# A change to a kernel

A Trainium2 kernel in raw Bass. Each change is traced through the code before it is run; then its result is given, and at the end why.

## The inputs

From the reference program:

~~~python
D_MODEL = 1024
BATCH = 1
SEQ = 1024
DEPTH = 1
CONV_WIDTH = D_MODEL // 2
RWKV_WIDTH = D_MODEL - CONV_WIDTH
RWKV_HEAD = 64
RWKV_HEADS = RWKV_WIDTH // RWKV_HEAD
CONV_K = 31
DECAY_LORA = 64
A_LORA = 64
GATE_LORA = 160
D_FF = 2816
FFN_CONV_K = 3
N_RWKV_IN = 3 * RWKV_WIDTH + DECAY_LORA + A_LORA + GATE_LORA
N_IN = 2 * CONV_WIDTH + N_RWKV_IN
RWKV_SPLITS = (RWKV_WIDTH, 2 * RWKV_WIDTH, 3 * RWKV_WIDTH,
               3 * RWKV_WIDTH + DECAY_LORA, 3 * RWKV_WIDTH + DECAY_LORA + A_LORA)
RMS_EPS = 1e-6
LN_EPS = 1e-5
LNX_EPS = 64e-5
DEPTH_2 = 2
HEAD_DIM = 64
ATTN_WIDTH = D_MODEL
N_Q_HEADS = ATTN_WIDTH // HEAD_DIM
N_KV_HEADS = N_Q_HEADS // 4
Q_PER_KV = N_Q_HEADS // N_KV_HEADS
KV_WIDTH = N_KV_HEADS * HEAD_DIM
WINDOW = 128
ATTN_BLOCK = 128
D_INNER = D_MODEL
SSM_HEAD_DIM = 64
N_SSM_HEADS = D_INNER // SSM_HEAD_DIM
N_SSM_GROUPS = 2
SSM_HEADS_PER_GROUP = N_SSM_HEADS // N_SSM_GROUPS
D_STATE = 128
CONV_WIDTH_2 = 4
CHUNK = 128
RMS_EPS_2 = 1e-5
def setup_inputs(seed=0):
    out = dict(first_inputs(seed))
    for name, value in second_inputs(seed + 1).items():
        if name != "x":
            out[name + "_2"] = value
    return out
def setup_inputs(seed=0):
    import zlib
    import numpy as np
    out = dict(_drawn_inputs(seed))
    spreads = {}
    factors = {'mix_post_g': 3.131,
     'conv_dw_b': 6.601,
     'conv_ln_g': 3.947,
     'conv_ln_b': 8.0,
     'w2': 4.409,
     'k_k': 4.347,
     'k_a': 3.777,
     'lnx_g': 5.781,
     'lnx_b': 8.0,
     'ffn_pre_g': 2.762,
     'ffn_post_g': 3.897,
     'ffn_dw_b': 6.919,
     'conv_b_2': 5.768,
     'd_skip_2': 2.752,
     'ssm_norm_w_2': 8.0,
     'sinks_2': 5.386}
    for name, (base, spread) in spreads.items():
        noise = np.random.default_rng([zlib.crc32(name.encode()), seed]).standard_normal(out[name].shape)
        drawn = base * np.exp(spread * noise) if base else spread * noise
        out[name] = __import__('jax').numpy.asarray(drawn.astype(out[name].dtype))
    for name, factor in factors.items():
        out[name] = (out[name] * factor).astype(out[name].dtype)
    return out
~~~

## The kernel

This version passes the check below. Parts that the changes do not touch are left out, as marked.

~~~python
from collections import namedtuple
from contextlib import ExitStack
import numpy as np
import concourse.bass as bass
from concourse import mybir
F32 = mybir.dt.float32
F32R = mybir.dt.float32r
ACT = mybir.ActivationFunctionType
ALU = mybir.AluOpType
AX = mybir.AxisListType.X
P = 128
T = 1024
D = 1024
TT = T // P
KT = D // P
# ... lines 16 to 20 left out
HD = 64
# ... lines 22 to 33 left out
DI = 1024
SH = DI // HD
SG = 2
# ... lines 37 to 68 left out
    block = (r // BLK) == (n // BLK)
# ... lines 70 to 85 left out
def alloc(m, ctx, name, shape, dtype=F32):
    m.tensors += 1
    return ctx.enter_context(m.nc.sbuf_tensor(f"{name}_sb{m.tensors}", shape, dtype))
# ... lines 89 to 92 left out
    def __init__(self, nc, t):
        self.nc, self.t = nc, t
        self.ctx = ExitStack()
        self.tensors = 0
        self.phases = 0
        self.used = []
# ... lines 99 to 101 left out
    m.PS = m.ctx.enter_context(nc.psum_tensor("PS", [P, 8, 512], F32))
    m.cols = sb("cols", [P, NCOLS])
# ... lines 104 to 106 left out
    m.small = sb("small", [P, 64])
    m.silu_c = sb("silu_c", [P, KT])
    m.HT = None
    m.col = lambda name, k=0, n=1: m.cols[:, COLS[name][0] + k:COLS[name][0] + k + n]
    m.const = lambda name: m.consts[:, CONSTS[name][0]:CONSTS[name][0] + CONSTS[name][1]]
    return m
class Chain:
    def __init__(self, eng, sem):
        self.eng, self.sem, self.n = eng, sem, 0
    def __call__(self, ins):
        self.n += 1
        ins.then_inc(self.sem, 1)
        self.eng.wait_ge(self.sem, self.n)
def phase(m, names):
    m.phases += 1
    handles = [m.nc.alloc_semaphore(f"{n}_{m.phases}") for n in names.split()]
    m.used += handles
    return namedtuple("Signals", names)(*handles)
# ... lines 125 to 130 left out
    def __init__(self, m, s, sub, slots, bank, row):
        self.m, self.s, self.sub, self.slots, self.bank, self.row = m, s, sub, slots, bank, row
        self.k_in = [s.k_in0, s.k_in1, s.k_in2, s.k_in3, s.k_in4, s.k_in5, s.k_in6, s.k_in7]
    def load(self, sp, k):
        at = 3 * D * self.sub
# ... lines 136 to 144 left out
    def move(self, act):
        act.wait_ge(self.s.rows, 1)
        self.m.nc.scalar.copy(self.row, self.m.PS[:, self.bank, :]).then_inc(self.s.rows_out, 1)
# ... lines 148 to 156 left out
        both = m.small[:, 32:32 + 2 * KT]
        turned = m.PS[:, self.bank, :].rearrange("p (c g a) -> p g c a", c=4, g=4)[:, :, :, 0]
# ... lines 159 to 166 left out
def bank2(m, b, rows=P):
    return m.PS[0:rows, 2 * b:2 * b + 2, :].rearrange("p a b -> p (a b)")
# ... lines 169 to 171 left out
    def __init__(self, m, src, norm, HH, HL, X, ev, ada_room=None):
        self.m, self.src, self.norm, self.HH, self.HL = m, src, norm, HH, HL
        self.X, self.ev = X, ev.rearrange("p (a b) -> p a b", a=2)
        self.s = s = phase(m, self.signals + (self.ada_signals if ada_room else ""))
        self.x_in = [s.in0, s.in1, s.in2, s.in3, s.in4, s.in5, s.in6, s.in7]
        self.ada = AdaRows(m, s, norm, ada_room[:-1], KT - 1, ada_room[-1]) if ada_room else None
        self.rstd, self.eps = m.small[:, TT:2 * TT], m.small[:, 2 * TT:2 * TT + 1]
        self.sums = m.small[:, 0:TT]
# ... lines 180 to 184 left out
    def sync(self, sp, first_weights=None):
# ... lines 186 to 276 left out
def half_product(m, pe, WH, WL, HH, HL, bank, half, ready=None):
# ... lines 278 to 285 left out
    nc, t, PS = m.nc, m.t, m.PS
# ... lines 287 to 294 left out
        block = ctx.enter_context(nc.Block())
# ... lines 296 to 303 left out
        rows = width
# ... lines 305 to 307 left out
        pair = lambda n: n % 4
# ... lines 309 to 421 left out
    nc, t, PS = m.nc, m.t, m.PS
    QW = 2 * P
    SLOTS = 3
    with ExitStack() as ctx:
        SQ = alloc(m, ctx, "squares", [P, 2, T])
# ... lines 427 to 438 left out
        block = ctx.enter_context(nc.Block())
        R = lambda q: RKQ[:, q]
        K = lambda q: RKQ[:, CT + q]
        Q = lambda q: RKQ[:, 2 * CT + q]
        eps = m.small[:, 0:1]
        both = m.small[:, 32:32 + 2 * KT]
        rows = lambda g: slice(32 * g, 32 * g + 32)
        part = lambda g: slice(QW * g, QW * (g + 1))
        pair = lambda n: PS[:, 2 * n:2 * n + 2, :].rearrange("p a b -> p (a b)")
        wide = lambda n: PS[:, 2 * n:2 * n + 2, :]
# ... lines 449 to 477 left out
            def spread(n, q, src, sem, count):
                pick = m.const("headpick")[:, q * P:(q + 1) * P]
                for a in range(2):
                    for b in range(2):
                        g = 2 * b + a
                        last = pe.matmul(PS[:, 2 * n + b, part(a)], pick[rows(g)], src[rows(g)], start=True, stop=True)
                    last.then_inc(sem, 1)
                    if a == 0:
                        pe.wait_ge(sem, count)
# ... lines 487 to 583 left out
            def square(q):
                if q >= 2:
                    act.wait_ge(s.ss, q - 1)
                nc.scalar.activation(SQ[:, q % 2], K(q), ACT.Square, scale=m.col("k_k", q)).then_inc(s.sq, 1)
# ... lines 588 to 591 left out
            def exps(q):
                act.wait_ge(s.scan, q + 1)
                act.wait_ge(s.kmod, min(q + 3, CT))
                if q >= 2:
                    act.wait_ge(s.ex_done, q - 1)
                nc.scalar.activation(EX[:, q % 2, 0], CS[:, q], ACT.Exp, scale=DECAY).then_inc(s.ex, 1)
                nc.scalar.activation(EX[:, q % 2, 1], CS[:, q], ACT.Exp, scale=-DECAY).then_inc(s.ex, 1)
# ... lines 599 to 642 left out
        def _(pool):
            pool.wait_ge(s.lnc, 1)
            for q in range(CT):
                nc.gpsimd.tensor_tensor(MIX[:, q], MIX[:, q], LB[:], ALU.subtract).then_inc(s.centred, 1)
# ... lines 647 to 721 left out
    nc, t, PS = m.nc, m.t, m.PS
# ... lines 723 to 731 left out
        S = alloc(m, ctx, "state", [P, 3, CT, HD])
        st = alloc(m, ctx, "stats", [P, 2, 4, RH])
# ... lines 734 to 742 left out
        block = ctx.enter_context(nc.Block())
        state = lambda k, c: S[:, (2 * k + c) % 3]
# ... lines 745 to 759 left out
        plan = []
# ... lines 761 to 778 left out
        plan = [step for _, step in sorted(plan, key=lambda step: round(step[0], 3))]
        count, filled, emptied, before, last_in, done = {"act": 0, "dve": 0}, {}, {}, {}, {}, 0
        for k, g, name, eng, banks in plan:
# ... lines 782 to 793 left out
        def empty(eng, key):
            who, n = emptied[key]
            eng.wait_ge(s.act if who == "act" else s.dve, n)
        every = [(f, par, 4 * par + f, 2 * f + par) for f in range(CT) for par in range(2)]
        half = lambda c: slice(c * CH, (c + 1) * CH)
# ... lines 799 to 801 left out
        def _(sp):
            sp.dma_start(LNX[:, 0], t.lnx_g.to_broadcast([P, CW])).then_inc(s.rows_in, 16)
            sp.dma_start(LNX[:, 1], t.lnx_b.to_broadcast([P, CW])).then_inc(s.rows_in, 16)
# ... lines 805 to 959 left out
            def square(k):
                empty(act, (k, k % 2, "Y"))
                nc.scalar.activation(Y2k(k), Yk(k), ACT.Square).then_inc(s.squared, 1)
            def root(k):
                act.wait_ge(s.varied, k + 1)
                nc.scalar.activation(st[:, k % 2, 1], st[:, k % 2, 1], ACT.Sqrt, scale=1.0 / HD, bias=m.small[:, 0:1]
                                     ).then_inc(s.rooted, 1)
# ... lines 967 to 1118 left out
    nc, t, PS = m.nc, m.t, m.PS
# ... lines 1120 to 1125 left out
        tmp = alloc(m, ctx, "scaled", [P, 2, D])
# ... lines 1127 to 1129 left out
        block = ctx.enter_context(nc.Block())
        ss, rstd, eps = m.small[:, 0:TT], m.small[:, TT:2 * TT], m.small[:, 2 * TT:2 * TT + 1]
        G = TT // 2
# ... lines 1133 to 1225 left out
    nc, t, PS = m.nc, m.t, m.PS
# ... lines 1227 to 1233 left out
        block = ctx.enter_context(nc.Block())
# ... lines 1235 to 1313 left out
def down_projection(m, MID, GM, src, dst, ahead):
    nc, t, PS = m.nc, m.t, m.PS
    SLOTS, LAST = 5, 4
    with ExitStack() as ctx:
# ... lines 1318 to 1323 left out
        X = MID[:, 0:TT]
# ... lines 1325 to 1327 left out
        block = ctx.enter_context(nc.Block())
        ss, base, rstd, eps = (m.small[:, 2 * i * TT:2 * (i + 1) * TT] for i in range(4))
        eps = eps[:, 0:1]
# ... lines 1331 to 1347 left out
        def _(pool):
            for i in range(len(steps)):
                pool.wait_ge(raw_in[i % 2], 16 * (i // 2 + 1))
                if i >= SLOTS:
                    pool.wait_ge(s.used, i - SLOTS + 1)
                nc.gpsimd.tensor_copy(WH[:, i % SLOTS], RAW[:, i % 2]).then_inc(s.whigh, 1)
                pool.wait_ge(s.whigh, i + 1)
                nc.gpsimd.tensor_tensor(WL[:, i % SLOTS], RAW[:, i % 2], WH[:, i % SLOTS], ALU.subtract
                                        ).then_inc(s.split, 1)
# ... lines 1357 to 1385 left out
        def _(act):
# ... lines 1387 to 1410 left out
            for k in range(TT):
# ... lines 1412 to 1416 left out
                nc.scalar.activation(rstd[:, k:k + 1], ss[:, TT + k:TT + k + 1], ACT.Sqrt, scale=1.0 / D,
                                     bias=base[:, k:k + 1]).then_inc(s.rooted, 1)
# ... lines 1419 to 1439 left out
class Ahead:
    def __init__(self, m, raw, layer, w, at):
        self.raw = raw
        self.src = w[:, at:at + P].rearrange("(k p) n -> p k n", p=P)
        self.ahead_in = m.nc.alloc_semaphore(f"ahead_in_{layer}")
    def load(self, sp):
        sp.dma_start(self.raw, self.src).then_inc(self.ahead_in, 16)
class TurnedIn:
    def __init__(self, m, HH, HL):
        self.m, self.HH, self.HL = m, HH, HL
        self.s = phase(m, "turned high low")
    def at(self, n):
        return slice(None), n % KT, slice(n // KT * NH, (n // KT + 1) * NH)
    def tensor(self, pe, half):
        m, s = self.m, self.s
        for n in range(half * KT, half * KT + KT):
# ... lines 1456 to 1461 left out
            last.then_inc(s.turned, 1)
    def ready(self, pe, half, k):
        pe.wait_ge(self.s.low, half * KT + k + 1)
    def scalar(self, act):
        for n in range(2 * KT):
            act.wait_ge(self.s.turned, n + 1)
            self.m.nc.scalar.copy(self.HH[self.at(n)], self.m.PS[:, n % 4, :]).then_inc(self.s.high, 1)
    def vector(self, dve):
        for n in range(2 * KT):
            dve.wait_ge(self.s.high, n + 1)
# ... lines 1472 to 1483 stand in the diff
        sp.dma_start(self.rows[:, 1], self.a_log.to_broadcast([P, SH])).then_inc(self.s.par_in, 16)
    def scalar_raw(self, act):
        s, nc = self.s, self.m.nc
        act.wait_ge(s.par_in, 32)
        nc.scalar.activation(self.rows[:, 1], self.rows[:, 1], ACT.Exp).then_inc(s.e, 1)
        act.wait_ge(s.ab, 1)
        nc.scalar.activation(self.tmp[:, 0], self.DT[:], ACT.Abs).then_inc(s.e, 1)
        act.wait_ge(s.e, 2)
        nc.scalar.activation(self.tmp[:, 1], self.tmp[:, 0], ACT.Exp, scale=-1.0).then_inc(s.e, 1)
    def scalar_sums(self, act):
        s, nc = self.s, self.m.nc
        act.wait_ge(s.sums, 1)
        nc.scalar.activation(self.EI[:], self.sums, ACT.Exp).then_inc(s.ex, 1)
        nc.scalar.mul(self.NA[:], self.sums, -1.0).then_inc(s.acs, 1)
    def scalar_ends(self, act):
        s, nc = self.s, self.m.nc
        act.wait_ge(s.last, 1)
# ... lines 1501 to 1506 stand in the diff
        ax, e, sv, z, poly = (self.tmp[:, i] for i in range(5))
        by_head = lambda ap: ap.rearrange("p (c h) -> p c h", h=SH)
        every = lambda row: row.unsqueeze(1).to_broadcast([P, TT, SH])
        dve.wait_ge(s.par_in, 32)
        v.tensor_tensor(by_head(self.DT[:]), by_head(self.DT[:]), every(self.rows[:, 0]), ALU.add).then_inc(s.ab, 1)
        dve.wait_ge(s.e, 3)
        do(v.tensor_scalar(sv, e, 2.0, None, ALU.add))
        do(v.reciprocal(sv, sv))
        do(v.tensor_tensor(sv, sv, e, ALU.mult))
        do(v.tensor_tensor(z, sv, sv, ALU.mult))
# ... lines 1517 to 1521 left out
        do(v.scalar_tensor_tensor(out=self.DT[:], in0=self.DT[:], scalar=0.0, in1=poly, op0=ALU.max, op1=ALU.add))
        do(v.scalar_tensor_tensor(out=by_head(self.DA[:]), in0=by_head(self.DT[:]), scalar=-1.0,
                                  in1=every(self.rows[:, 1]), op0=ALU.mult, op1=ALU.mult))
        dve.wait_ge(s.acs, 1)
        dve.wait_ge(s.last, 1)
        dve.wait_ge(s.ex, 2)
        v.tensor_tensor(self.DE[:], self.ends, self.NA[:], ALU.add).then_inc(s.ex, 1)
    def tensor_sums(self, pe):
        pe.wait_ge(self.s.chain, 5 + 2 * 7 + 3)
        pe.matmul(self.sums, self.m.const("tri"), self.DA[:], start=True, stop=True).then_inc(self.s.sums, 1)
# ... lines 1532 to 1537 stand in the diff
    with ExitStack() as ctx:
        KH = alloc(m, ctx, "k", [P, 4, T])
        V = alloc(m, ctx, "v", [P, TT, KVW])
# ... lines 1541 to 1543 left out
        ST = alloc(m, ctx, "staged", [P, 2, T])
# ... lines 1545 to 1556 left out
        block = ctx.enter_context(nc.Block())
# ... lines 1558 to 1573 left out
        before = {job: sum(o[0] in ("xbc", "zs") for o in staged[:j] if slot[o] == slot[job])
# ... lines 1575 to 1582 left out
        pair = lambda n: 2 + n % 2
# ... lines 1584 to 1604 left out
        def _(pe):
            def half_tile(n, half):
# ... lines 1607 to 1610 left out
                bank = 2 * pair(n) + half
                cols = slice(half * NH, (half + 1) * NH)
                for k in range(KT):
                    if n == 0:
                        x.ready(pe, half, k)
                    for a, b in ((WH, HH), (WH, HL), (WL, HH)):
                        last = pe.matmul(PS[:, bank, :], a[:, n % 2, k], b[:, k, cols],
                                         start=k == 0 and a is WH and b is HH, stop=k == KT - 1 and a is WL)
                if half:
                    last.then_inc(s.tile, 1)
            def scores(u):
                g, nb = units[u]
# ... lines 1623 to 1629 stand in the diff
                    at, b = (i // 2) * 2 * P, HD * (i % 2)
                    last = pe.matmul(PS[:, 2 * (u % 2) + i % 2, at + lo(nb):at + 2 * P],
                                     QT[b:b + HD, 2 * (g % 2) + i // 2, nb * P:(nb + 1) * P],
# ... lines 1633 to 1635 left out
            def turn(u):
                g, nb = units[u]
                pe.wait_ge(s.probs, u + 1)
                for a in range(2):
                    if a == 0 and nb == 0:
                        pe.sem_inc(s.turned, 1)
# ... lines 1642 to 1718 left out
        def _(act):
# ... lines 1720 to 1727 left out
            def evacuate(n):
# ... lines 1729 to 1755 left out
                else:
                    ch = layer * XT + i
                    nc.scalar.activation(st, src, ACT.Identity, bias=m.col("conv_b_2", ch),
                                         scale=m.col("conv_w_2", ch * CK2 + CK2 - 1)).then_inc(s.tap, 1)
# ... lines 1760 to 1767 left out
            def exps(u):
                g, nb = units[u]
                act.wait_ge(s.neg, u + 1)
                nc.scalar.activation(ES[:, u % 2], ES[:, u % 2], ACT.Exp).then_inc(s.exps, 1)
                for i in range(G4):
                    p = SC[:, u % 2, i, lo(nb):2 * P]
                    nc.scalar.activation(p, p, ACT.Exp, bias=NM[:, u % 2, i:i + 1],
                                         accum_out=DN[:, u % 2, i:i + 1]).then_inc(s.exps, 1)
# ... lines 1776 to 1798 left out
            for u in range(N + 1):
                if u:
                    move0(u - 1)
                if u < N:
                    exps(u)
                evacuate(F + u - 1)
                if u:
                    finish(F + u - 2)
                if u > 1 and u % TT == 1:
# ... lines 1808 to 1813 stand in the diff
        def _(dve):
            do = Chain(dve, s.chain)
            v = nc.vector
            def bias(u):
# ... lines 1818 to 1821 left out
                if u >= 2:
                    dve.wait_ge(s.turned, 2 * (u - 1))
                for i in range(G4):
                    h, at = G4 * g + i, (i // 2) * 2 * P
                    ins = v.tensor_tensor_reduce(
# ... lines 1827 to 1838 left out
            def inverse(u):
# ... lines 1840 to 1842 left out
            def taps(n):
                kind, i = jobs[n]
# ... lines 1845 to 1847 left out
                ch, st = layer * XT + i, ST[:, slot[kind, i]]
                for tap in range(1, CK2):
                    ins = v.scalar_tensor_tensor(out=st[:, tap:T], in0=bank2(m, pair(n))[:, 0:T - tap],
# ... lines 1851 to 1855 left out
            def gate(u):
                g, nb = units[u]
                dve.wait_ge(s.outed, u + 1)
                if nb == 0:
                    free(dve, where["za", 2 * g + 1])
                a = AT[:, 2 * (g % 2):2 * (g % 2) + 2, nb * P:(nb + 1) * P]
                v.tensor_tensor(a, PS[:, 2 * (u % 2), 0:2 * P].rearrange("p (i q) -> p i q", i=2), a, ALU.mult
                                ).then_inc(s.gated, 1)
            x.vector(dve)
            dve.wait_ge(s.small_free, 2)
            step.vector(dve)
            dve.wait_ge(s.sink_in, 16)
            for u in range(N + 1):
                if u < N:
                    bias(u)
                if u:
                    move1(u - 1)
                if u < N:
                    inverse(u)
# ... lines 1875 to 2079 stand in the diff
    Q = 2 * KT
    SLOTS, BACK, LAST = 4, 8, 5
    with ExitStack() as ctx:
# ... lines 2083 to 2086 left out
        WH = alloc(m, ctx, "w_high", [P, SLOTS, NH], F32R)
        WL = alloc(m, ctx, "w_low", [P, SLOTS, NH], F32R)
# ... lines 2089 to 2092 left out
        block = ctx.enter_context(nc.Block())
        sums = m.small[:, 0:2 * TT].rearrange("p (a b) -> p a b", a=2)
        minus_mean, rstd, squares, eps = (m.small[:, i * TT:(i + 1) * TT] for i in range(2, 6))
        eps = eps[:, 0:1]
        X = HT
        tiles = list(range(KT, Q)) + list(range(KT))
# ... lines 2099 to 2209 left out
            def normalise(k):
                dve.wait_ge(s.root, k + 1)
                v.reciprocal(rstd[:, k:k + 1], rstd[:, k:k + 1]).then_inc(s.inverse, 1)
                v.scalar_tensor_tensor(out=X[:, k], in0=X[:, k], scalar=minus_mean[:, k:k + 1], in1=LN[:, 0],
                                       op0=ALU.add, op1=ALU.mult).then_inc(s.chain, 1)
                dve.wait_ge(s.inverse, k + 1)
                dve.wait_ge(s.chain, k + 1)
                v.scalar_tensor_tensor(out=X[:, k], in0=X[:, k], scalar=rstd[:, k:k + 1], in1=LN[:, 1],
                                       op0=ALU.mult, op1=ALU.add).then_inc(s.out, 1)
# ... lines 2219 to 2228 left out
def first_block(m, gate, x_mid, dst, ahead):
    nc, t = m.nc, m.t
    with ExitStack() as whole:
        GM = [gate, on_the_right(m, whole, "gate", [P, D])[:]]
        with ExitStack() as mixing:
            MIX = alloc(m, mixing, "mix", [P, CT, T])
            V = alloc(m, mixing, "values", [P, CT, T])
            with ExitStack() as operands:
# ... lines 2237 to 2239 left out
                RKQ = alloc(m, operands, "rkq", [P, 3 * CT, T])
                with ExitStack() as parts:
                    HH = alloc(m, parts, "h_high", [P, KT, T], F32R)
                    with ExitStack() as early:
                        ADA = alloc(m, early, "ada_rows", [P, KT, T])
                    HL = alloc(m, parts, "h_low", [P, KT, T], F32R)
# ... lines 2246 to 2257 left out
            tiles = [V[:, q] for q in range(CT)] + [MIX[:, q] for q in range(CT)]
            out_projection(m, tiles, t.w_out, GM[0], alloc(m, mixing, "x_tokens", [P, TT, D]), x_mid)
        recycle(m)
        with ExitStack() as ctx:
            MID = alloc(m, ctx, "mid", [P, FT, T])
            with ExitStack() as parts:
                HH, HL = (alloc(m, parts, n, [P, KT, T], F32R) for n in ("h_high", "h_low"))
                up_projection(m, MID, HH, HL, NormedIn(m, x_mid, 1, HH, HL, MID[:, 0:TT], MID[:, TT]))
            down_projection(m, MID, GM[1], x_mid, dst, ahead)
def second_layer(m, i, src, dst, primed, after):
    t = m.t
# ... lines 2269 to 2283 stand in the diff
    between = lambda name: nc.dram_tensor(name, (T, D), F32, kind="Internal").ap()
    x_mid, x1, x2 = between("after_mixing"), between("after_first_block"), between("after_first_layer")
    shared = on_the_right(m, m.ctx, "gate_or_weights", [P, D])[:]
    weights = [Ahead(m, shared.rearrange("p (k n) -> p k n", k=KT), i, t.w_in_2[i], O_K) for i in range(LAYERS)]
    first_block(m, shared, x_mid, x1, weights[0])
    m.HT = alloc(m, m.ctx, "HT_2", [P, KT, T])
# ... lines 2290 to 2327 left out
def kernel(**inputs):
# ... lines 2329 to 2334 left out
    tensors = {
        n: nc.dram_tensor(n, a.shape, _mybir.dt.from_np(a.dtype), kind="ExternalInput").ap()
# ... lines 2337 to 2343 left out
~~~

## The check

Each version is built for the chip and then run in the instruction-level simulator with its race detector on. The run must end, and the outputs must be finite and agree with the reference within bounds. A version can fail by a data race, a semaphore race, a deadlock, NaN or inf, wrong values, a read of memory that it has not written, or a refusal by the build. The simulator fills memory that was never written with NaN and refuses most reads of bytes that still belong to an earlier tile.

## Change 1, to the kernel above

~~~diff
--- before.py
+++ after.py
@@ -1472,12 +1472,12 @@
             self.m.nc.vector.tensor_tensor(self.HL[self.at(n)], self.m.PS[:, n % 4, :], self.HH[self.at(n)],
                                            ALU.subtract).then_inc(self.s.low, 1)
 class StepSizes:
-    def __init__(self, m, ctx, dt_bias, a_log, DT, NA, EI, DE, CD, DA):
-        self.m, self.dt_bias, self.a_log = m, dt_bias, a_log
+    def __init__(self, m, ctx, dt_bias, a_log, DT, NA, EI, DE, CD, DA, rows_d):
+        self.m, self.dt_bias, self.a_log, self.rows_d = m, dt_bias, a_log, rows_d
         self.DT, self.NA, self.EI, self.DE, self.CD, self.DA = DT, NA, EI, DE, CD, DA
         self.rows = alloc(m, ctx, "dt_rows", [P, 2, SH])
         self.tmp = alloc(m, ctx, "dt_tmp", [P, 5, TT * SH])
-        self.s = phase(m, "par_in ab e chain sums acs last ex")
+        self.s = phase(m, "par_in ab e chain sums acs last ex turned row_out")
         self.sums, self.ends = m.PS[:, 0, 0:TT * SH], m.PS[:, 2, 0:TT * SH]
     def sync(self, sp):
         sp.dma_start(self.rows[:, 0], self.dt_bias.to_broadcast([P, SH])).then_inc(self.s.par_in, 16)
@@ -1501,6 +1501,10 @@
         nc.scalar.activation(self.CD[:], self.ends, ACT.Exp).then_inc(s.ex, 1)
         act.wait_ge(s.ex, 3)
         nc.scalar.activation(self.DE[:], self.DE[:], ACT.Exp)
+        act.wait_ge(s.turned, 1)
+        nc.scalar.copy(self.tmp[:, 0], self.m.PS[:, 3, 0:TT * SH]).then_inc(s.ex, 1)
+        act.wait_ge(s.ex, 4)
+        act.dma_start(self.rows_d, self.tmp[:, 0]).then_inc(s.row_out, 16)
     def vector(self, dve):
         s, v = self.s, self.m.nc.vector
         do = Chain(dve, s.chain)
@@ -1532,6 +1536,7 @@
     def tensor_ends(self, pe):
         pe.wait_ge(self.s.acs, 1)
         pe.matmul(self.ends, self.m.const("minus_last"), self.NA[:], start=True, stop=True).then_inc(self.s.last, 1)
+        pe.transpose(self.m.PS[:, 3, 0:TT * SH], self.NA[:], self.m.const("ident")).then_inc(self.s.turned, 1)
 def projections_and_attention(m, layer, w, sinks, HH, HL, x, step, attn_d, xbc_d, gate_d, primed):
     nc, t, PS = m.nc, m.t, m.PS
     G4 = 4
@@ -1623,7 +1628,7 @@
                 if u >= 2:
                     pe.wait_ge(s.gated, u - 1)
                 if u == 1:
-                    pe.wait_ge(step.s.ex, 3)
+                    pe.wait_ge(step.s.ex, 4)
                 if nb == 0:
                     free(pe, where["q", 2 * g + 1])
                 for i in range(G4):
@@ -1808,6 +1813,7 @@
                     store_attention(u // TT - 1)
             store_attention(KVH - 1)
             act.wait_ge(s.stored, 16 * KVH)
+            act.wait_ge(step.s.row_out, 16)
             act.wait_ge(stage[0], 16 * sum(slot[j] == 0 for j in staged if j[0] in ("xbc", "zs")))
             act.wait_ge(stage[1], 16 * sum(slot[j] == 1 for j in staged if j[0] in ("xbc", "zs")))
         @block.vector
@@ -1875,205 +1881,274 @@
                 if u:
                     taps(F + u - 1)
                     gate(u - 1)
-def state_space(m, d_skip, xbc_d, gate_d, DT, DA, NA, EI, DE, CD):
+def state_space(m, d_skip, xbc_d, gate_d, rows_d, DT, A, NA, EI, DE, CD):
     nc, t, PS, HT = m.nc, m.t, m.PS, m.HT
-    BF16 = mybir.dt.bfloat16
     GW = DI // SG
+    SLOTS = 3
     with ExitStack() as ctx:
         SQ = alloc(m, ctx, "gated_squares", [P, KT, P])
-        RS = alloc(m, ctx, "inverse_rms", [P, 2, SG, P])
+        RS = alloc(m, ctx, "inverse_rms", [P, 2, HD])
         XB = alloc(m, ctx, "xbc", [P, XT, T])
         ZS = alloc(m, ctx, "z_gate", [P, KT, T])
-        E = alloc(m, ctx, "decays", [P, SH, P])
-        XS = alloc(m, ctx, "x_by_token", [P, DI])
-        XDT = alloc(m, ctx, "x_dt", [P, DI])
-        XDE = alloc(m, ctx, "x_dt_decayed", [P, DI])
+        E = alloc(m, ctx, "decays", [P, SLOTS, SH, P])
+        XDT = alloc(m, ctx, "x_dt", [P, 2, DI])
+        XDE = alloc(m, ctx, "x_dt_decayed", [P, 2, DI])
         Y = alloc(m, ctx, "y", [P, 2, DI])
-        tmp = alloc(m, ctx, "y_tmp", [P, DI])
-        BC = alloc(m, ctx, "b_and_cb", [P, 512])
-        S = alloc(m, ctx, "state", [P, DI])
-        DS = alloc(m, ctx, "skip_rows", [P, SH])
+        BC = alloc(m, ctx, "b_and_cb", [P, 2, 512])
+        S = alloc(m, ctx, "state", [P, 2, DI])
+        SKIP = alloc(m, ctx, "skip_diagonal", [P, KT, P])
+        skip = alloc(m, ctx, "skip_rows", [P, SH])
         eps = m.small[:, 0:1]
-        identb = ctx.enter_context(nc.sbuf_tensor(f"ident_bf16_{m.phases}", [P, P], BF16))
-        negb = ctx.enter_context(nc.sbuf_tensor(f"neg_bf16_{m.phases}", [P, 4, P], BF16))
-        s = phase(m, "rows_in x_in0 x_in1 z_in pe act dve pool masks m_ready chain y_sum squared inverse normed")
+        s = phase(m, "skip_in row_in0 row_in1 row_in2 x_in0 x_in1 z_in b x yo st yd g ss spread kept cb moved small xdt xde "
+                     "yo_out st_out y gate grown floored exps masked squared rooted inverse normed")
+        row_in = [s.row_in0, s.row_in1, s.row_in2]
         block = ctx.enter_context(nc.Block())
-        order = [("B", "act", 7, 1), ("R0", "act", 4, 1), ("X", "act", 0, 2), ("R1", "act", 5, 1),
-                 ("R2", "act", 4, 1), ("R3", "act", 5, 1), ("G", "dve", 0, 2),
-                 ("YO", "dve", 2, 2), ("ST", "dve", 6, 2), ("SS", "act", 4, 1), ("YD", "dve", 0, 2)]
-        plan = [(c - (name in ("G", "SS")), name, eng, bank, n) for c in range(TT) for name, eng, bank, n in order
-                if name not in ("G", "SS") or c]
-        plan += [(TT - 1, "G", "dve", 0, 2), (TT - 1, "SS", "act", 4, 1)]
-        count, filled, emptied, before, last_in = {"act": 0, "dve": 0}, {}, {}, {}, {}
-        for i, (c, name, eng, bank, n) in enumerate(plan):
-            count[eng] += 1
-            filled[c, name], emptied[c, name] = i + 1, (eng, count[eng])
-            before[c, name] = sorted({last_in[b] for b in range(bank, bank + n) if b in last_in})
-            for b in range(bank, bank + n):
-                last_in[b] = (c, name)
-        def empty(eng, key):
-            who, n = emptied[key]
-            eng.wait_ge(s.act if who == "act" else s.dve, n)
         by_head = lambda ap: ap.rearrange("p (h c) -> p h c", h=SH)
         wide = lambda ap, c: ap[:, c * SH:(c + 1) * SH].unsqueeze(2).to_broadcast([P, SH, HD])
+        cols = lambda c: slice(c * P, (c + 1) * P)
+        X_ST, YO_YD, G_RS = (slice(b, b + 2) for b in (0, 2, 6))
+        heads = lambda pair: PS[:, pair, :].rearrange("p a (h c) -> p (a h) c", c=HD)
+        tiles = lambda pair: PS[:, pair, :].rearrange("p a (b c) -> p (a b) c", b=4)
         @block.sync
         def _(sp):
-            sp.dma_start(DS[:], d_skip.to_broadcast([P, SH])).then_inc(s.rows_in, 16)
-            for cols, sem in ((slice(0, P), s.x_in0), (slice(P, T), s.x_in1)):
-                sp.dma_start(XB[:, :, cols], xbc_d[:, :, cols].rearrange("k p t -> p k t")).then_inc(sem, 16)
+            def rows(c):
+                sp.dma_start(E[:, c % SLOTS], rows_d[c * SH:(c + 1) * SH].unsqueeze(0).to_broadcast([P, SH, P])
+                             ).then_inc(row_in[c % SLOTS], 16)
+            rows(0)
+            sp.dma_start(XB[:, :, 0:P], xbc_d[:, :, 0:P].rearrange("k p t -> p k t")).then_inc(s.x_in0, 16)
+            sp.dma_start(skip[:], d_skip.to_broadcast([P, SH])).then_inc(s.skip_in, 16)
+            rows(1)
+            sp.dma_start(XB[:, :, P:T], xbc_d[:, :, P:T].rearrange("k p t -> p k t")).then_inc(s.x_in1, 16)
+            rows(2)
             sp.dma_start(ZS[:], gate_d.rearrange("k p t -> p k t")).then_inc(s.z_in, 16)
+            for c in range(SLOTS, TT):
+                sp.wait_ge(s.yd, c - SLOTS + 1)
+                rows(c)
         @block.tensor
         def _(pe):
-            pe.wait_ge(s.masks, 3)
+            def b_and_cb(c):
+                if c:
+                    pe.wait_ge(s.moved, c)
+                    pe.wait_ge(s.cb, c)
+                for g in range(SG):
+                    pe.transpose(PS[:, 4, g * P:(g + 1) * P], XB[:, KT + g, cols(c)], m.const("ident"))
+                for g in range(SG):
+                    last = pe.matmul(PS[:, 4, (2 + g) * P:(3 + g) * P], XB[:, KT + g, cols(c)],
+                                     XB[:, KT + SG + g, cols(c)], start=True, stop=True)
+                last.then_inc(s.b, 1)
+            def x_turned(c):
+                if c:
+                    pe.wait_ge(s.st_out, c)
+                for q in range(KT):
+                    last = pe.transpose(PS[:, q // 4, (q % 4) * P:(q % 4 + 1) * P], XB[:, q, cols(c)], m.const("ident"))
+                last.then_inc(s.x, 1)
+            def from_state(c):
+                pe.wait_ge(s.st_out, c)
+                pe.wait_ge(s.y, c)
+                for g in range(SG):
+                    last = pe.matmul(PS[:, 2 + g, :], XB[:, KT + SG + g, cols(c)], S[:, c % 2, g * GW:(g + 1) * GW],
+                                     start=True, stop=True)
+                last.then_inc(s.yo, 1)
+            def to_state(c):
+                pe.wait_ge(s.moved, c + 1)
+                pe.wait_ge(s.xde, c + 1)
+                for g in range(SG):
+                    last = pe.matmul(PS[:, g, :], BC[:, c % 2, g * P:(g + 1) * P], XDE[:, c % 2, g * GW:(g + 1) * GW],
+                                     start=True, stop=True)
+                last.then_inc(s.st, 1)
+            def within(c):
+                pe.wait_ge(s.xdt, c + 1)
+                if c:
+                    pe.wait_ge(s.yo_out, c)
+                else:
+                    pe.wait_ge(s.small, 2)
+                for q in range(KT):
+                    pe.matmul(PS[:, 2 + q // 4, (q % 4) * P:(q % 4 + 1) * P], XB[:, q, cols(c)], SKIP[:, q],
+                              start=q % 4 == 0, stop=False, skip_group_check=True)
+                for h in range(SH):
+                    if h % 8 == 0:
+                        pe.wait_ge(s.masked, 2 * c + h // 8 + 1)
+                    last = pe.matmul(PS[:, 2 + h // 8, (h % 8) * HD:(h % 8 + 1) * HD], E[:, c % SLOTS, h],
+                                     XDT[:, c % 2, h * HD:(h + 1) * HD], start=False, stop=True, skip_group_check=True)
+                last.then_inc(s.yd, 1)
+            def y_turned(c):
+                pe.wait_ge(s.y, c + 1)
+                if c:
+                    pe.wait_ge(s.normed, c)
+                for q in range(KT):
+                    last = pe.transpose(PS[:, 6 + q // 4, (q % 4) * P:(q % 4 + 1) * P],
+                                        Y[:, c % 2, q * P:(q + 1) * P], m.const("ident"))
+                last.then_inc(s.g, 1)
+            def square_sums(c):
+                pe.wait_ge(s.squared, c + 1)
+                if c:
+                    pe.wait_ge(s.rooted, c)
+                for q in range(KT // SG):
+                    for r in range(4):
+                        g, a = r // 2, r % 2
+                        last = pe.matmul(PS[32 * r:32 * r + 32, 5, 0:HD], m.const("ones")[:, 0:32],
+                                         SQ[:, g * (KT // SG) + q, a * HD:(a + 1) * HD], start=q == 0,
+                                         stop=q == KT // SG - 1)
+                last.then_inc(s.ss, 1)
+            def spread(c):
+                pe.wait_ge(s.inverse, c + 1)
+                for a in range(2):
+                    for g in range(SG):
+                        r = slice(32 * (2 * g + a), 32 * (2 * g + a) + 32)
+                        last = pe.matmul(PS[:, 6 + g, a * HD:(a + 1) * HD], m.const("headpick")[r, 0:P], RS[r, c % 2],
+                                         start=True, stop=True)
+                    last.then_inc(s.spread, 1)
+                    if a == 0:
+                        pe.wait_ge(s.spread, 2 * c + 1)
             pe.wait_ge(s.x_in0, 16)
-            for c, name, eng, bank, n in plan:
-                if (c, name) == (1, "B"):
-                    pe.wait_ge(s.x_in1, 16)
-                for key in before[c, name]:
-                    empty(pe, key)
-                B = PS[:, bank, :]
-                cols = slice(c * P, (c + 1) * P)
-                if name == "X":
-                    for q in range(KT):
-                        last = pe.transpose(PS[:, bank + q // 4, (q % 4) * P:(q % 4 + 1) * P], XB[:, q, cols],
-                                            m.const("ident"))
-                elif name == "B":
-                    for g in range(SG):
-                        pe.transpose(B[:, g * P:(g + 1) * P], XB[:, KT + g, cols], m.const("ident"))
-                    for g in range(SG):
-                        last = pe.matmul(B[:, (2 + g) * P:(3 + g) * P], XB[:, KT + g, cols],
-                                         XB[:, KT + SG + g, cols], start=True, stop=True)
-                elif name[0] == "R":
-                    r = int(name[1])
-                    pe.matmul(B, identb[:], negb[:].rearrange("p a b -> p (a b)"), start=True, stop=False,
-                              skip_group_check=True)
-                    for i in range(4):
-                        at = c * SH + 4 * r + i
-                        last = pe.matmul(B[:, i * P:(i + 1) * P], DA[:, at:at + 1].to_broadcast([P, P]),
-                                         m.const("tri"), start=False, stop=i == 3, skip_group_check=True)
-                elif name == "G":
-                    pe.wait_ge(s.y_sum, c + 1)
-                    for q in range(KT):
-                        last = pe.transpose(PS[:, bank + q // 4, (q % 4) * P:(q % 4 + 1) * P],
-                                            Y[:, c % 2, q * P:(q + 1) * P], m.const("ident"))
-                elif name == "SS":
-                    pe.wait_ge(s.squared, c + 1)
-                    for g in range(SG):
-                        for q in range(KT // SG):
-                            last = pe.matmul(B[:, g * P:(g + 1) * P], m.const("ones"), SQ[:, g * (KT // SG) + q],
-                                             start=q == 0, stop=q == KT // SG - 1)
-                elif name == "YO":
-                    if c:
-                        empty(pe, (c - 1, "ST"))
-                    for g in range(SG):
-                        last = pe.matmul(PS[:, bank + g, :], XB[:, KT + SG + g, cols], S[:, g * GW:(g + 1) * GW],
-                                         start=True, stop=True)
-                elif name == "ST":
-                    empty(pe, (c, "B"))
-                    pe.wait_ge(s.pool, 3 * c + 3)
-                    for g in range(SG):
-                        last = pe.matmul(PS[:, bank + g, :], BC[:, g * P:(g + 1) * P], XDE[:, g * GW:(g + 1) * GW],
-                                         start=True, stop=True)
-                elif name == "YD":
-                    pe.wait_ge(s.m_ready, 4 * c + 4)
-                    for h in range(SH):
-                        last = pe.matmul(PS[:, bank + h // 8, (h % 8) * HD:(h % 8 + 1) * HD], E[:, h],
-                                         XDT[:, h * HD:(h + 1) * HD], start=True, stop=True)
-                last.then_inc(s.pe, 1)
+            b_and_cb(0)
+            x_turned(0)
+            for c in range(TT):
+                if c >= 2:
+                    spread(c - 2)
+                if c:
+                    from_state(c)
+                if c < TT - 1:
+                    to_state(c)
+                if c:
+                    y_turned(c - 1)
+                within(c)
+                if c + 1 < TT:
+                    if c == 0:
+                        pe.wait_ge(s.x_in1, 16)
+                    b_and_cb(c + 1)
+                    x_turned(c + 1)
+                if c:
+                    square_sums(c - 1)
+            spread(TT - 2)
+            y_turned(TT - 1)
+            square_sums(TT - 1)
+            spread(TT - 1)
         @block.scalar
         def _(act):
-            def squares(c):
-                empty(act, (c, "G"))
+            def move(c):
+                act.wait_ge(s.b, c + 1)
+                if c >= 2:
+                    act.wait_ge(s.st, c - 1)
+                nc.scalar.copy(BC[:, c % 2, 0:2 * P], PS[:, 4, 0:2 * P]).then_inc(s.moved, 1)
+            def exps(c):
+                e = E[:, c % SLOTS]
+                act.wait_ge(row_in[c % SLOTS], 16 * (c // SLOTS + 1))
+                for h in range(SH):
+                    at = c * SH + h
+                    nc.scalar.activation(e[:, h], e[:, h], ACT.Relu, bias=A[:, at:at + 1]).then_inc(s.floored, 1)
+                act.wait_ge(s.floored, SH * (c + 1))
+                nc.scalar.activation(e, e, ACT.Exp, scale=-1.0).then_inc(s.exps, 1)
+            def square(c):
+                act.wait_ge(s.gate, c + 1)
                 if c:
-                    act.wait_ge(s.pe, filled[c - 1, "SS"])
-                nc.scalar.activation(SQ[:], HT[:, :, c * P:(c + 1) * P], ACT.Square).then_inc(s.squared, 1)
-            for c, name, eng, bank, n in plan:
-                if eng != "act":
-                    continue
-                if name == "SS":
-                    squares(c)
-                act.wait_ge(s.pe, filled[c, name])
-                B = PS[:, bank, :]
-                both = bank2(m, bank // 2)
-                if name == "X":
-                    if c:
-                        act.wait_ge(s.pool, 3 * c)
-                    ins = nc.scalar.copy(XS[:], both)
-                elif name == "B":
-                    ins = nc.scalar.copy(BC[:], B)
-                elif name[0] == "R":
-                    for i in range(4):
-                        h = 4 * int(name[1]) + i
-                        ins = nc.scalar.activation(E[:, h], B[:, i * P:(i + 1) * P], ACT.Exp,
-                                                   bias=NA[:, c * SH + h:c * SH + h + 1])
-                elif name == "SS":
-                    if c >= 2:
-                        act.wait_ge(s.normed, c - 1)
-                    ins = nc.scalar.activation(RS[:, c % 2], B[:, 0:SG * P].rearrange("p (g n) -> p g n", g=SG),
-                                               ACT.Sqrt, scale=1.0 / GW, bias=eps)
-                ins.then_inc(s.act, 1)
-        @block.gpsimd
-        def _(pool):
-            pool.wait_ge(s.rows_in, 16)
-            v = nc.gpsimd
+                    act.wait_ge(s.ss, c)
+                nc.scalar.activation(SQ[:], HT[:, :, cols(c)], ACT.Square).then_inc(s.squared, 1)
+            def root(c):
+                act.wait_ge(s.ss, c + 1)
+                if c >= 2:
+                    act.wait_ge(s.spread, 2 * c - 2)
+                nc.scalar.activation(RS[:, c % 2], PS[:, 5, 0:HD], ACT.Sqrt, scale=1.0 / GW, bias=eps).then_inc(s.rooted, 1)
+            act.wait_ge(s.kept, 1)
+            exps(0)
+            move(0)
             for c in range(TT):
-                empty(pool, (c, "X"))
                 if c:
-                    pool.wait_ge(s.pe, filled[c - 1, "YD"])
-                v.tensor_tensor(by_head(XDT[:]), by_head(XS[:]), wide(DT, c), ALU.mult).then_inc(s.pool, 1)
-                if c >= 2:
-                    pool.wait_ge(s.pe, filled[c - 2, "G"])
-                v.tensor_tensor(by_head(Y[:, c % 2]), by_head(XS[:]), DS[:].unsqueeze(2).to_broadcast([P, SH, HD]),
-                                ALU.mult).then_inc(s.pool, 1)
-                pool.wait_ge(s.pool, 3 * c + 1)
-                v.tensor_tensor(by_head(XDE[:]), by_head(XDT[:]), wide(DE, c), ALU.mult).then_inc(s.pool, 1)
+                    square(c - 1)
+                if c + 1 < TT:
+                    move(c + 1)
+                    exps(c + 1)
+                if c:
+                    root(c - 1)
+            square(TT - 1)
+            root(TT - 1)
         @block.vector
         def _(dve):
             v = nc.vector
-            do = Chain(dve, s.chain)
-            v.tensor_copy(identb[:], m.const("ident")).then_inc(s.masks, 1)
-            v.tensor_copy(negb[:], m.const("neg_up").unsqueeze(1).to_broadcast([P, 4, P])).then_inc(s.masks, 1)
+            def masked(c):
+                dve.wait_ge(s.moved, c + 1)
+                if c >= 2:
+                    dve.wait_ge(s.masked, 2 * c - 2)
+                v.tensor_tensor(BC[:, c % 2, 2 * P:4 * P].rearrange("p (g n) -> p g n", g=SG),
+                                PS[:, 4, 2 * P:4 * P].rearrange("p (g n) -> p g n", g=SG),
+                                m.const("tri").unsqueeze(1).to_broadcast([P, SG, P]), ALU.mult).then_inc(s.cb, 1)
+            def weigh(c):
+                dve.wait_ge(s.exps, c + 1)
+                dve.wait_ge(s.cb, c + 1)
+                for g in range(SG):
+                    e = E[:, c % SLOTS, 8 * g:8 * g + 8]
+                    cb = BC[:, c % 2, (2 + g) * P:(3 + g) * P].unsqueeze(1).to_broadcast([P, SH // SG, P])
+                    v.tensor_tensor(e, e, cb, ALU.mult).then_inc(s.masked, 1)
+            def inputs(c):
+                dve.wait_ge(s.x, c + 1)
+                if c >= 2:
+                    dve.wait_ge(s.yd, c - 1)
+                v.tensor_tensor(by_head(XDT[:, c % 2]), heads(X_ST), wide(DT, c), ALU.mult).then_inc(s.xdt, 1)
+                v.tensor_tensor(by_head(XDE[:, c % 2]), heads(X_ST), wide(DE, c), ALU.mult).then_inc(s.xde, 1)
+            def gate(c):
+                dve.wait_ge(s.g, c + 1)
+                if c == 0:
+                    dve.wait_ge(s.z_in, 16)
+                v.tensor_tensor(HT[:, :, cols(c)], tiles(G_RS), ZS[:, :, cols(c)], ALU.mult).then_inc(s.gate, 1)
+            def invert(c):
+                dve.wait_ge(s.rooted, c + 1)
+                v.reciprocal(RS[:, c % 2], RS[:, c % 2]).then_inc(s.inverse, 1)
+            def normalise(c):
+                dve.wait_ge(s.spread, 2 * c + 2)
+                h = HT[:, :, cols(c)].rearrange("p (g k) n -> p g k n", g=SG)
+                v.tensor_tensor(h, h, PS[:, G_RS, 0:P].unsqueeze(2).to_broadcast([P, SG, KT // SG, P]), ALU.mult
+                                ).then_inc(s.normed, 1)
             v.memset(eps, RMS_EPS_2)
-            v.memset(S[:], 0.0).then_inc(s.masks, 1)
-            dve.wait_ge(s.rows_in, 16)
-            def gate(c):
-                dve.wait_ge(s.z_in, 16)
-                dve.wait_ge(s.pe, filled[c, "G"])
-                v.tensor_tensor(HT[:, :, c * P:(c + 1) * P],
-                                PS[:, 0:2, :].rearrange("p a (b c) -> p (a b) c", b=4),
-                                ZS[:, :, c * P:(c + 1) * P], ALU.mult).then_inc(s.dve, 1)
-            def normalise(c):
-                empty(dve, (c, "SS"))
-                v.reciprocal(RS[:, c % 2], RS[:, c % 2]).then_inc(s.inverse, 1)
-                dve.wait_ge(s.inverse, c + 1)
-                h = HT[:, :, c * P:(c + 1) * P].rearrange("p (g k) n -> p g k n", g=SG)
-                v.tensor_tensor(h, h, RS[:, c % 2].unsqueeze(2).to_broadcast([P, SG, KT // SG, P]), ALU.mult
-                                ).then_inc(s.normed, 1)
+            v.tensor_scalar(A[:], NA[:], -1.0, None, ALU.mult).then_inc(s.kept, 1)
+            v.tensor_tensor(DE[:], DE[:], DT[:], ALU.mult).then_inc(s.kept, 1)
+            dve.wait_ge(s.skip_in, 16)
+            for a in range(2):
+                half = slice(a * HD, (a + 1) * HD)
+                v.tensor_tensor(SKIP[half], m.const("ident")[half].unsqueeze(1).to_broadcast([HD, KT, P]),
+                                skip[half].rearrange("p (q a) -> p a q", a=2)[:, a].unsqueeze(2).to_broadcast([HD, KT, P]),
+                                ALU.mult).then_inc(s.small, 1)
+            masked(0)
+            dve.wait_ge(s.kept, 2)
+            inputs(0)
+            weigh(0)
             for c in range(TT):
-                for r in range(4):
-                    empty(dve, (c, "B"))
-                    empty(dve, (c, f"R{r}"))
-                    cb = BC[:, (2 + r // 2) * P:(3 + r // 2) * P].unsqueeze(1).to_broadcast([P, 4, P])
-                    v.tensor_tensor(E[:, 4 * r:4 * r + 4], E[:, 4 * r:4 * r + 4], cb, ALU.mult).then_inc(s.m_ready, 1)
+                y = Y[:, c % 2]
+                if c:
+                    dve.wait_ge(s.yo, c)
+                    if c >= 2:
+                        dve.wait_ge(s.g, c - 1)
+                    v.tensor_tensor(by_head(y), heads(YO_YD), wide(EI, c), ALU.mult).then_inc(s.yo_out, 1)
+                    if c < TT - 1:
+                        v.tensor_tensor(by_head(S[:, (c + 1) % 2]), by_head(S[:, c % 2]), wide(CD, c), ALU.mult
+                                        ).then_inc(s.grown, 1)
+                if c >= 2:
+                    normalise(c - 2)
+                if c < TT - 1:
+                    dve.wait_ge(s.st, c + 1)
+                    after = S[:, (c + 1) % 2]
+                    if c:
+                        dve.wait_ge(s.grown, c)
+                        v.tensor_tensor(after, after, PS[:, X_ST, :].rearrange("p a b -> p (a b)"), ALU.add
+                                        ).then_inc(s.st_out, 1)
+                    else:
+                        v.tensor_copy(after, PS[:, X_ST, :].rearrange("p a b -> p (a b)")).then_inc(s.st_out, 1)
                 if c:
                     gate(c - 1)
-                pair = lambda b: PS[:, b:b + 2, :].rearrange("p a (h c) -> p (a h) c", c=HD)
-                y = by_head(Y[:, c % 2])
-                dve.wait_ge(s.pe, filled[c, "YO"])
-                v.tensor_tensor(by_head(tmp[:]), pair(2), wide(EI, c), ALU.mult).then_inc(s.dve, 1)
-                do(v.tensor_tensor(by_head(S[:]), by_head(S[:]), wide(CD, c), ALU.mult))
-                dve.wait_ge(s.dve, emptied[c, "YO"][1])
-                dve.wait_ge(s.pool, 3 * c + 2)
-                do(v.tensor_tensor(Y[:, c % 2], Y[:, c % 2], tmp[:], ALU.add))
-                dve.wait_ge(s.pe, filled[c, "ST"])
-                v.tensor_tensor(S[:], S[:], PS[:, 6:8, :].rearrange("p a b -> p (a b)"), ALU.add).then_inc(s.dve, 1)
-                dve.wait_ge(s.pe, filled[c, "YD"])
-                v.tensor_tensor(y, y, pair(0), ALU.add).then_inc(s.dve, 1)
-                dve.wait_ge(s.dve, emptied[c, "YD"][1])
-                v.sem_inc(s.y_sum, 1)
+                dve.wait_ge(s.yd, c + 1)
                 if c:
-                    normalise(c - 1)
+                    dve.wait_ge(s.yo_out, c)
+                    v.tensor_tensor(by_head(y), by_head(y), heads(YO_YD), ALU.add).then_inc(s.y, 1)
+                else:
+                    v.tensor_copy(by_head(y), heads(YO_YD)).then_inc(s.y, 1)
+                if c + 1 < TT:
+                    masked(c + 1)
+                    inputs(c + 1)
+                    weigh(c + 1)
+                if c:
+                    invert(c - 1)
+            normalise(TT - 2)
             gate(TT - 1)
+            invert(TT - 1)
             normalise(TT - 1)
 def mix_and_norm(m, layer, w, ln_g, ln_b, attn_d, src, dst, ahead):
     nc, t, PS, HT = m.nc, m.t, m.PS, m.HT
@@ -2269,15 +2344,16 @@
     row = lambda ap: ap[i:i + 1]
     scratch = lambda name, tiles: m.nc.dram_tensor(f"{name}_{i}", (tiles, P, T), F32, kind="Internal").ap()
     attn_d, xbc_d, gate_d = scratch("attn", KT), scratch("xbc", XT), scratch("gate", KT)
+    rows_d = m.nc.dram_tensor(f"running_sums_{i}", (TT * SH, P), F32, kind="Internal").ap()
     with ExitStack() as whole:
         DT, DA, NA, EI, DE, CD = (alloc(m, whole, n, [P, TT * SH]) for n in ("dt", "dta", "na", "ei", "de", "cd"))
         with ExitStack() as ctx:
             HH, HL = (alloc(m, ctx, n, [P, KT, T], F32R) for n in ("x_high", "x_low"))
             x = TurnedIn(m, HH, HL)
-            step = StepSizes(m, ctx, row(t.dt_bias_2), row(t.a_log_2), DT, NA, EI, DE, CD, DA)
+            step = StepSizes(m, ctx, row(t.dt_bias_2), row(t.a_log_2), DT, NA, EI, DE, CD, DA, rows_d)
             projections_and_attention(m, i, t.w_in_2[i], row(t.sinks_2), HH, HL, x, step, attn_d, xbc_d, gate_d,
                                       primed)
-        state_space(m, row(t.d_skip_2), xbc_d, gate_d, DT, DA, NA, EI, DE, CD)
+        state_space(m, row(t.d_skip_2), xbc_d, gate_d, rows_d, DT, DA, NA, EI, DE, CD)
     mix_and_norm(m, i, t.w_out_2[i], row(t.ln_g_2), row(t.ln_b_2), attn_d, src, dst, after)
 def hybrid_kernel(nc, t):
     m = make(nc, t)
~~~

### Trace

1. Hunks in order.
   - `StepSizes` gains `rows_d` and semaphores `turned`, `row_out`.
   - `scalar_ends` gains a copy of PSUM bank 3 into `tmp[:, 0]` and a DMA to `rows_d`.
   - `tensor_ends` gains a transpose of `NA` into bank 3.
   - PE at `u == 1` waits `ex` 4; ACT waits `row_out` at the end.
   - `state_space` is rewritten: the Pool block and plan go, and E gets 3 slots loaded from DRAM. Banks are 0-1 (X, ST), 2-3 (YO, YD), 4 (B, CB), 5 (SS), 6-7 (G, spread).
   - `second_layer` allocates `rows_d` as (128, 128) and passes `DA` as `A`.

2. `ex` counting: EI gives 1, CD 2, the DVE add into DE 3 after its `wait_ge(s.ex, 2)`, and the copy 4 after ACT's own wait for 3. Each threshold has one meaning. `self.NA[:]` is [128, 128], so its transpose fits 512 bytes of bank 3, and row `c*SH+h` of `rows_d` holds minus the running sum of that head and chunk over tokens. Is `tmp[:, 0]` still read by DVE? The copy follows `turned`, which follows `acs`, `sums` and `chain` 22, the end of the printed chain, so any such read is over.

3. Is bank 3 free around the transpose? Scores at u=1 write banks 2 and 3, and `pe.wait_ge(step.s.ex, 4)` now covers the copy. Earlier, `TurnedIn` used `n % 4`; its DVE reads precede `step.vector` on that in-order queue, so `chain` 22 lies behind them. Projection tiles use banks 4-7. How V and the raw step sizes use banks is left out. The DMA source and `rows_d` are protected by `act.wait_ge(step.s.row_out, 16)` before the block ends.

4. Space in `state_space`, bytes per partition: SQ 4096, RS 512, XB 49152, ZS 32768, E 24576, XDT 8192, XDE 8192, Y 8192, BC 4096, S 8192, SKIP 4096, skip 64, giving 152128. HT 32768, the shared gate 4096 and the six step tensors 3072 bring 192064. About 20 KiB of the 208 KiB remains for `cols`, `consts` and small pieces, whose widths are not printed. The semaphores rise by 20 a layer (33 for 15, plus two); `recycle` is not printed.

5. E values. The load gives E[s,h,t] = -cum[t]; `A` is -NA = cum[s]. Relu gives max(0, cum[s]-cum[t]), and Exp with scale -1 gives exp(cum[t]-cum[s]) for t >= s and at most 1 elsewhere. No overflow is possible. Is the other triangle removed? `masked` multiplies CB[s,t] by `tri`, and `tri` as lhsT producing prefix sums is 1 for s <= t. The result is right. DE becomes DE*DT, so XDE = X*DT*DE as before.

6. E slots: chunk 3 reuses slot 0 after `sp.wait_ge(s.yd, 1)`, and `within(0)` lies behind ACT and DVE's uses through `masked`. `row_in0` expects 16, 32, 48 for chunks 0, 3, 6, with one load in flight at a time. ACT's `kept` 1 is the A write, the first increment; `floored` reaches 16(c+1) before the Exp.

7. PSUM accumulation in `within`. `start=q % 4 == 0` clears the bank's bits; q=1..3 find clear bits and overwrite disjoint columns. The 64-column head products then find set bits and add, as the Trainium skill's PSUM page states for a matmul without first_mm. SKIP is diagonal, with head 2q+a on half a, matching channel order. `small` 2 covers both halves, and each half's inputs start in the same quadrant.

8. Trips. c=0: PE `to_state(0)` waits `moved` 1 and `xde` 1; DVE supplies inputs before weighing. `within(0)` waits `masked` 1, 2. DVE then copies ST(0) into S[1], then YD into Y[0]. PE `b_and_cb(1)` has `moved` 1 and `cb` 1; `x_turned(1)` waits `st_out` 1. DVE's `masked(1)` needs `moved` 2, which ACT gives after `b` 2. Nothing circles.
   c=1: `from_state(1)` waits `st_out` 1, `y` 1; DVE waits `yo` 1, scales S[1] into S[0], then adds ST(1). Is S[1]'s own DVE write complete? `yo` follows PE's wait on `st_out`, which closes that.
   c=2: `spread(0)` waits `inverse` 1 from the end of DVE's trip 1; `normalise(0)` waits `spread` 2; `y_turned(1)` waits `normed` 1. Each source is earlier in its queue.
   c=7: no `to_state`; `x_turned(7)` used `st_out` 7. Tail: `inverse` 7, `normed` 7, `y` 8, `squared` 8, `rooted` 7, `inverse` 8 are all reachable. ACT's `move(7)` asks `st` 6 of 7.

9. Reuse with two slots. XDT and XDE at c wait `yd` c-1, and `to_state(c-2)` precedes `within(c-2)` on PE. Y waits `g` c-1. BC's left half waits `st` c-1; its right half waits `masked` 2c-2. RS waits `spread` 2c-2; SQ waits `ss` c. S[(c+1)%2] was last read by `from_state(c-1)`, before `yo` c. Bank 4 has two reading engines, but DVE waits `moved` c+1 first, so no collision arises.

10. Row and column tiling. In `square_sums`, outputs at partitions 0, 32, 64, 96 are separate quadrants, so interleaved starts do not clear one another. Could `spread` put two row tiles into one bank at once? The skill's PSUM page calls that a collision. For a=0 the tiles are row groups 0 and 2, in banks 6 and 7; a=1 puts groups 1 and 3 in the same banks, after `pe.wait_ge(s.spread, 2 * c + 1)`. MATMULs complete in order, so the increment on the last covers both. The operand `headpick[r, 0:P]` must pick one row per column in every group. Its builder is left out, but the first block uses it in each group to give each output channel its head's value; all 32 rows of RS are equal here.

11. Banks 6-7: `y_turned(c)` waits `normed` c; `gate(c)` waits `g`; `spread(c)` comes after inverse, root, square and gate. `eps` is written by DVE before `kept` 1, which ACT waits for.

12. No fault stands on printed lines. The riskiest access is the second row tile in banks 6-7, closed by the wait on `spread` 2c+1. Bank 3's omitted users, the semaphore total and `headpick`'s contents remain unseen. The forecast is a pass.

Verdict before the run: it passes the check (chance of passing: 79 in 100).

### Result

The version passed the check.

## Why change 1 passed

A near version failed with a data race:

~~~text
PsumBankConflict: PSUM bank conflict (core 0): Activation READ(PS) and the earlier DVE READ(PS) both use PSUM bank 4, partitions 0-31, and nothing orders them: the earlier instruction is DVE instruction #1242 and engine Activation is only synchronized with DVE instructions through #1238.
Prior Instruction I-15945 : DVE TensorTensor wait:S[b_12]>=1 out=[dt.float32@b_and_cb_sb98_set+256:[[1024, 128], [1, 256]]] in=[dt.float32@PS_set+2304:[[4096, 128], [1, 256]], dt.float32@consts_sb2_set+1280:[[2752, 128], [0, 2], [1, 128]]] op=AluOpType.mult  update:S[cb_12]++1
[cut]
~~~

From that version to this one:

~~~diff
--- before.py
+++ after.py
@@ -2057,6 +2057,6 @@
                     square(c - 1)
                 if c + 1 < TT:
+                    move(c + 1)
                     exps(c + 1)
-                    move(c + 1)
                 if c:
                     root(c - 1)
@@ -2067,5 +2067,5 @@
             v = nc.vector
             def masked(c):
-                dve.wait_ge(s.b, c + 1)
+                dve.wait_ge(s.moved, c + 1)
                 if c >= 2:
                     dve.wait_ge(s.masked, 2 * c - 2)
~~~

Hunk 6 could most easily break at PSUM bank 4. `b_and_cb` puts turned B and the CB product in that one bank, then two engines read it: ACT copies columns `0:2 * P` in `move`, and DVE multiplies columns `2 * P:4 * P` in `masked`. The columns differ, but the deciding rule, from the message and the PSUM page alike, concerns the bank and quadrant: two engines may not access it unordered, and reads against reads count.

`dve.wait_ge(s.moved, c + 1)` makes DVE start only after ACT's copy is complete. On the return, PE waits `moved` and `cb` before rewriting the bank, so the next `move` follows the previous `masked`.

The near version had `dve.wait_ge(s.b, c + 1)`, releasing both readers on the same PE increment. Its message names the DVE TensorTensor with `S[b_12]>=1`, updating `cb_12`: that is `masked(0)`. The ACT read is cut off; likely `move(0)`, since `move(1)` waits `b` 2, which comes after `cb` 1.

Swapping `move` and `exps` adds no ordering between ACT and DVE; it lets DVE be released earlier. The wait change alone was not run. In the kernel before the change turned B and CB lay in bank 7, and only ACT read them there, copying the whole bank into `BC`; DVE read that bank only for ST, ordered through PE.

On a chip. No chip run of this version is shown, and a pass in the simulator leaves that open.

The trace in hindsight. Step 9 decided it: "DVE waits `moved` c+1 first, so no collision arises", the very line on which the near version differs. One clause of step 9 is false: `from_state(c-1)` is not the last reader of `S[(c+1)%2]`, since from c=2 on DVE's own product with `wide(CD, c)` in trip c-1 reads it later. That read is harmless: trip c-1 waits on `grown` after it, on the same queue. 

Recounted: 152128 and 192064 bytes, 33 names against 15 plus two, `chain` 22, `st` 6 of 7.

Step 12 ranked the `spread` row tiles as riskiest; the near run points to bank 4, which step 9 had closed.

Steps 3, 4, 5 and 10 rested on left-out lines: bank 3's other users, the widths and semaphore total, the contents of `tri`, and `headpick`. The pass settles these for the simulator's check only.

To carry over. When a change makes a second engine read part of a PSUM bank directly, check that a wait orders the two readers, even for disjoint columns: a shared wait on the matmul that filled the bank does not.
